# A change to a kernel

A Trainium2 kernel in raw Bass. Each change is traced through the code before it is run; then its result is given, and at the end why.

## The inputs

From the reference program:

~~~python
D_MODEL = 1024
BATCH = 1
SEQ = 256
DEPTH = 2
EXPAND = 2
WIDTH = EXPAND * D_MODEL
HEAD_DIM = 128
A_HEADS = WIDTH // HEAD_DIM
B_HEADS = WIDTH // HEAD_DIM
N_A = DEPTH // 2
N_B = DEPTH - N_A
CHUNK = 64
Q_BLOCK = 128
EPS = 1e-6
HEAD_DIM_2 = 64
A_HEADS_2 = 8
A_KV_HEADS = 2
A_WIDTH = A_HEADS_2 * HEAD_DIM_2
A_KV_WIDTH = A_KV_HEADS * HEAD_DIM_2
IDX_HEADS = 4
IDX_DIM = 64
IDX_SCALE = (IDX_HEADS * IDX_DIM) ** -0.5
TOPK_MAX = 256
POOL_WINDOWS = (2, 4, 8, 16)
POOL_GROUP = 128
POOL_WIDTH = POOL_GROUP * len(POOL_WINDOWS)
EVEN_MIX_WIDTH = A_WIDTH + POOL_WIDTH
EVEN_IN_COLS = A_WIDTH + 2 * A_KV_WIDTH + IDX_HEADS * IDX_DIM + IDX_DIM + IDX_HEADS + POOL_WIDTH
C_HEADS = 16
C_WIDTH = C_HEADS * HEAD_DIM_2
D_FF = -(-8 * D_MODEL // (3 * 256)) * 256
N_EVEN = (DEPTH + 1) // 2
N_ODD = DEPTH // 2
_drawn_inputs = setup_inputs
def setup_inputs(seed=0):
    out = dict(first_inputs(seed))
    for name, value in second_inputs(seed + 1).items():
        if name != "x":
            out[name + "_2"] = value
    return out
def setup_inputs(seed=0):
    import zlib
    import numpy as np
    out = dict(_drawn_inputs(seed))
    spreads = {}
    factors = {'norm_g': 4.352,
     'a_onorm_g': 6.526,
     'kv_mod_b': 7.15,
     'kv_norm_g': 8.0,
     'kv_fb': 3.01,
     'k_norm_g': 8.0,
     'b_q_norm_g': 8.0,
     'ev_q_norm_g_2': 5.831,
     'ev_k_norm_g_2': 8.0,
     'norm_ffn_g_2': 5.614,
     'ev_pool_scale_2': 5.528}
    for name, (base, spread) in spreads.items():
        noise = np.random.default_rng([zlib.crc32(name.encode()), seed]).standard_normal(out[name].shape)
        drawn = base * np.exp(spread * noise) if base else spread * noise
        out[name] = __import__('jax').numpy.asarray(drawn.astype(out[name].dtype))
    for name, factor in factors.items():
        out[name] = (out[name] * factor).astype(out[name].dtype)
    return out
~~~

## The kernel

This version passes the check below. Parts that the changes do not touch are left out, as marked.

~~~python
from contextlib import ExitStack
import numpy as np
import concourse.bass as bass
from concourse import mybir
from concourse.alu_op_type import AluOpType as ALU
ACT = mybir.ActivationFunctionType
F32 = mybir.dt.float32
F32R = mybir.dt.float32r
I32 = mybir.dt.int32
X = mybir.AxisListType.X
P = 128
D = 1024
T = 256
NT = T // P
KD = D // P
W = 2048
HA = W // P
# ... lines 18 to 30 left out
LOW = -3e38
# ... lines 32 to 105 left out
def build(nc, a, const, mask, out):
# ... lines 107 to 109 left out
    FIRST = {}
    for n, (s, _) in enumerate(UNITS):
        FIRST.setdefault(s, n)
    with ExitStack() as ctx:
        def sb(name, shape, dt=F32):
            return ctx.enter_context(nc.sbuf_tensor(name, shape, dt))
        def sem(name):
            return ctx.enter_context(nc.semaphore(name))
        raw = sb("raw_weights", [P, NRAW, PIECE])
        w_hi = sb("w_hi", [P, NSPLIT * PART], F32R)
        w_lo = sb("w_lo", [P, NSPLIT * PART], F32R)
        with nc.sbuf_tensor("act_f32", [P, 2, 16 * T], F32) as act_f32:
            pass
        act_hi = sb("act_hi", [P, 16, T], F32R)
        act_lo = sb("act_lo", [P, 16, T], F32R)
        f_parts = sb("f_parts", [48, T], F32R)
        f_pick = sb("f_pick", [48, HA], F32R)
        big = sb("big", [P, 5, ARRAY])
# ... lines 128 to 139 stand in the diff
        inv_count = cst[:, 1280:1344].rearrange("p (g t) -> p g t", g=4)
        def grid(n, heads=HA):
            return big[:, n, 0:heads * T].rearrange("p (h t) -> p h t", h=heads)
        xn = big[:, 4, 0:NT * D].rearrange("p (t n) -> p t n", t=NT)
        SELF, KV = 0, KD
# ... lines 145 to 161 left out
        eps_t = small[:, 110:111]
# ... lines 163 to 173 left out
        def fox_chunk(h):
            return (KD + h) % HA
        def square_bank(n):
            return ps[:, 4 if 8 <= n < 16 else 4 + n % 2, :]
# ... lines 178 to 185 left out
        c_in, ident_in, masks_in, rows_a_in, rows_b_in, x_in, gate_b_in, out_stored = (sem(n) for n in (
            "c_in", "ident_in", "masks_in", "rows_a_in", "rows_b_in", "x_in", "gate_bias_in", "out_stored"))
# ... lines 188 to 190 left out
        unit_ready = sem("unit_ready")
# ... lines 192 to 209 left out
        for n, piece in enumerate(PIECES):
# ... lines 211 to 217 left out
            elif kind == "forget":
                src = by_k(slot(n)[:, 0:KD * HA]).rearrange("p k (a n) -> p k a n", a=1)
                add_half(n, src.to_broadcast([P, KD, 8, HA]), lambda v: v.rearrange("p (k a n) -> p k a n", k=KD, a=8))
            elif kind == "ev_small":
                w = by_k(slot(n)[:, 0:KD * 68])
                src = w[:, :, 0:HD2].rearrange("p k (a n) -> p k a n", a=1)
                add_half(n, src.to_broadcast([P, KD, 2, HD2]), lambda v: v.rearrange("p (k a n) -> p k a n", k=KD, a=2))
                add_half(n, w[:, :, 64:68], lambda v: by_k(v[:, 0:KD * 4]))
            elif kind == "ev_kv":
                w = by_k(slot(n))
                for g in range(2):
                    src = w[:, :, g * HD2:(g + 1) * HD2].rearrange("p k (a n) -> p k a n", a=1)
                    add_half(n, src.to_broadcast([P, KD, 2, HD2]),
                             lambda v: v.rearrange("p (k a n) -> p k a n", k=KD, a=2))
# ... lines 232 to 251 left out
        def wait_read(eng, stage, i):
            u = FIRST[stage] + i
            eng.wait_ge(unit_free[UNITS[u][1]], before(UNITS[u][1], u))
# ... lines 255 to 269 left out
        def st(name):
            if name not in S:
                S[name] = sem(name)
            return S[name]
# ... lines 274 to 280 stand in the diff
                     "ev_mixed "
                     "ds_logits ds_max ds_exp ds_prob ds_turned ds_tcopied ds_o ds_out "
                     "up_silu g_full g_hi sb_z sb_ln sb_soft sb_masked sb_log sb_exp sb_sel sb_o sb_out"
# ... lines 284 to 290 left out
        def piece_dma(n):
# ... lines 292 to 303 left out
            if kind == "forget":
                return by_k(s[:, 0:KD * HA]), col_tile(a["kv_w"], 2 * W, HA)
            if kind == "b_in":
                return wide, col_tile(a["b_w_in"][0], T * i, T)
            if kind == "ev_small":
                return by_k(s[:, 0:KD * 68]), col_tile(a["ev_w_in_2"][0], 1024, 68)
# ... lines 310 to 325 left out
        v_rows = [act_f32[:, t, KD * T:] for t in range(NT)]
        kst_sb = work[:, 0:512].rearrange("p (b t k) -> p b t k", b=2, t=2)
        att_sb = work[:, 512:1024].rearrange("p (b t c) -> p b t c", b=2, t=2)
        state = work[:, 1024:1792].rearrange("p (b n v) -> p b n v", b=2, n=3)
        o_sq = work[:, 1792:2304].rearrange("p (b t) -> p b t", b=2)
        o_r = work[:, 2304:2816].rearrange("p (b t) -> p b t", b=2)
        o_tmp = work[:, 2816:3072]
        o_full = work[:, 3072:3584].rearrange("p (b t) -> p b t", b=2)
        h_full = work[:, 2560:3584].rearrange("p (b n) -> p b n", b=2)
# ... lines 335 to 341 stand in the diff
        prob = big[:, 4, 768:768 + 3 * S3].rearrange("p (b n) -> p b n", b=3)
        probT = work[:, 2048:2048 + 2 * S3].rearrange("p (b n) -> p b n", b=2)
        evq = big[:, 0, 0:1024].rearrange("p (c t) -> p c t", c=4)
# ... lines 345 to 362 left out
        silu_a = work[:, 0:512].rearrange("p (b t) -> p b t", b=2)
        g_full = work[:, 512:1024].rearrange("p (b t) -> p b t", b=2)
        odq, odk = grid(0, 8), big[:, 0, 2048:4096].rearrange("p (h t) -> p h t", h=8)
        odv = big[:, 1, 0:2048].rearrange("p (t n) -> p t n", t=NT)
        def sb_ln_t(i):
            return work[:, (i % 2) * S3:(i % 2) * S3 + S3]
        def sb_brk(i):
            return work[:, (2 + i % 3) * S3:(2 + i % 3) * S3 + S3]
        def sb_prob(i):
            return work[:, (5 + i % 3) * S3:(5 + i % 3) * S3 + S3]
        block = ctx.enter_context(nc.Block())
        vec_rows = [work[:, 0:P], work[:, P:2 * P]]
        c_row = work[0:KD, 2 * P:3 * P]
        ROWS_A = sum(n for _, n in VEC_A)
        def vector_rows(eng, vecs, rows, sem_):
            r = 0
            for name, n in vecs:
                src = a[name]
                if len(src.shape) == 2:
                    src = src.rearrange("a b -> (a b)")
                eng.dma_start(rows[r:r + n, :], src.rearrange("(r c) -> r c", c=P)).then_inc(sem_, 16)
                r += n
        @block.gpsimd
        def _(pool):
            pool.memset(vec_rows[1], 0.0).then_inc(pool_chain, 1)
            pool.wait_ge(pool_chain, 1)
            pool.wait_ge(mod_summed, 8)
            vector_rows(pool, VEC_B, vec_rows[1], rows_b_in)
            r = sum(n for _, n in VEC_B)
            for i, name in enumerate(("ev_q_norm_g_2", "ev_k_norm_g_2")):
                for half in range(2):
                    pool.dma_start(vec_rows[1][r + i:r + i + 1, HD2 * half:HD2 * (half + 1)], a[name])\
                        .then_inc(rows_b_in, 16)
            pool.dma_start(gate[:, :], a["mod_b"][0:1, 2 * D:3 * D].to_broadcast([P, D])).then_inc(gate_b_in, 16)
            pool.dma_start(cst[:, 256:], const[:, 256:]).then_inc(masks_in, 16)
            pool.dma_start(att_mask[:, :, :], mask.rearrange("p (t c) -> p t c", t=2)).then_inc(masks_in, 16)
            pool.dma_start(forget_b, a["kv_fb"].rearrange("(h a) -> h a", a=1)).then_inc(fb_in, 16)
            def split_output(i, full, done, freed, chunk):
                pool.wait_ge(done, i + 1)
                pool.tensor_copy(act_hi[:, chunk, :], full).then_inc(st("out_hi"), 1)
                outs[0] += 1
                pool.wait_ge(st("out_hi"), outs[0])
                pool.tensor_tensor(act_lo[:, chunk, :], full, act_hi[:, chunk, :].bitcast(F32), ALU.subtract)\
                    .then_inc(freed, 1)
            outs = [0]
            for h in range(HA):
                split_output(h, o_full[:, h % 2, :], st("ot_ready"), st("ot_split"), h)
            pool.wait_ge(x_done, 4)
            pool.dma_start(gate[:, :], a["mod_b"][1:2, 2 * D:3 * D].to_broadcast([P, D])).then_inc(gate_b_in, 16)
            for u in range(4):
                pair = slice(2 * u, 2 * u + 2)
                wait_read(pool, "norm1", u)
                pool.tensor_copy(act_hi[:, pair, :], h_self[:, pair, :]).then_inc(self_hi, 1)
# ... lines 416 to 425 stand in the diff
            pool.wait_ge(st("fx_out"), HA)
            pool.memset(u_pad[:, :, 0:PAD], 0.0)
            pool.memset(run_a[:, 0:PAD], 0.0)
            link(pool.memset(run_b[:, 0:PAD], 0.0))
            for g in range(4):
# ... lines 431 to 438 left out
                pool.tensor_tensor(mixed[:, g, 0:PAD], src[:, PAD:2 * PAD], inv_count[:, g, :], ALU.mult)
                link(pool.tensor_scalar(mixed[:, g, PAD:], src[:, 2 * PAD:], 1.0 / step, None, ALU.mult))
                pool.tensor_tensor(mixed[:, g, :], mixed[:, g, :], u[:, PAD:], ALU.subtract).then_inc(st("ev_mixed"), 1)
            for c in range(HE // 2):
                split_output(c, o_full[:, c % 2, :], st("ds_out"), st("ds_split"), OUT2 + c)
            for i in range(HO + 3):
# ... lines 445 to 454 left out
                if i >= 4 and i % 2 == 0:
                    c = (i - 4) // 2
                    split_output(c, o_full[:, c % 2, :], st("sb_out"), st("sb_split"), OUT2 + c)
        down_half = {}
        @block.tensor
        def _(pe):
# ... lines 461 to 469 left out
            def used(s, ins=None):
                if ins is None:
                    half_use[s] = (unit_ready, unit[0])
# ... lines 473 to 484 left out
            def close_unit(ins, s):
                ins.then_inc(unit_ready, 1)
                unit_half[unit[0] - 1] = s
            def features(dst, s, base, fresh=None):
                wh, wl = by_k(half_flat(w_hi, s)), by_k(half_flat(w_lo, s))
                if fresh is not None:
                    if fresh < 2:
                        lo_sem, count = h_lo, 4 * fresh
                    else:
                        lo_sem, count = unit_free["v"], before("v", FIRST[f"norm{fresh}"]) - 1
# ... lines 495 to 501 left out
                    for k in range(KD):
                        if k % 2 == 0:
                            pe.wait_ge(lo_sem, count + k // 2 + 1)
# ... lines 505 to 520 left out
            def project_tokens(stage, kind, base):
                banks = [open_unit(stage) for _ in range(NT)]
                for piece in range(2):
# ... lines 524 to 530 left out
                    for t in range(NT):
# ... lines 532 to 539 left out
                        if piece == 1:
                            ins.then_inc(unit_ready, 1)
# ... lines 542 to 587 left out
            def norm(j):
                first = unit[0]
                banks = [open_unit(f"norm{j}") for _ in range(4)]
                for t in range(NT):
                    for k in range(KD):
# ... lines 593 to 596 left out
                        if t == NT - 1 and k % 2 == 1:
                            ins.then_inc(unit_ready, 1)
# ... lines 599 to 612 left out
            pe.wait_ge(ident_in, 16)
            pe.transpose(ps[:, 5, 0:KD], c_row, ident[0:KD, 0:KD]).then_inc(c_turned, 1)
# ... lines 615 to 679 left out
            def square_sums(h):
                pe.wait_ge(st("osq_ready"), h + 1)
                pe.matmul(ps[:, 2 + h % 2, T:2 * T], ones, o_sq[:, h % 2, :], start=True, stop=True)\
# ... lines 683 to 697 left out
                    square_sums(i - 3)
            pe.wait_ge(st("o_used"), HA)
# ... lines 700 to 723 stand in the diff
            used(s)
            pe.wait_ge(self_lo, 4)
# ... lines 726 to 745 left out
            def fox_logits(h):
                if h % 2 == 0:
                    wait_read(pe, "q", h // 2)
                if h == 0:
                    pe.wait_ge(st("nf_ready"), 1)
                    pe.wait_ge(st("hrstd_ready"), 8)
# ... lines 752 to 769 left out
            def fox_pv(h):
# ... lines 771 to 773 left out
                if h >= 1:
                    pe.wait_ge(st("fx_out"), h)
# ... lines 776 to 778 left out
                pe.matmul(bank[:, P:T], vh(0), probT[:, h % 2, P:2 * P], start=True, stop=False)
                pe.matmul(bank[:, P:T], vh(1), probT[:, h % 2, 2 * P:3 * P], start=False, stop=True)\
                    .then_inc(st("fx_o"), 1)
# ... lines 782 to 788 stand in the diff
                    fox_logits(i - 4)
                if i < HA:
                    s = next_half("b_in")
# ... lines 792 to 797 left out
                elif i < HA + 2:
# ... lines 799 to 803 left out
                    pe.wait_ge(st("fx_split"), i - HA + 1)
                    out_parts(s, fox_chunk(i - HA), [p for p in range(4) if p != spare], i == HA)
                    late.append(s)
                else:
                    if late:
                        wait_read(pe, "q", 7)
                        for k, s in enumerate(late):
                            used(s, out_parts(s, fox_chunk(k), [spare], k == 0))
                        late = []
                    pe.wait_ge(st("fx_split"), i - HA + 1)
                    out_half("b_out", fox_chunk(i - HA), False, False)
                if i >= 5:
                    fox_pv(i - 5)
            for k in range(5, HA):
                pe.wait_ge(st("fx_split"), k + 1)
                out_half("b_out", fox_chunk(k), False, k == HA - 1)
            norm(2)
            count = 16
# ... lines 822 to 826 left out
            wh, wl = (by_k(half_flat(w, s)[:, 0:KD * 4]) for w in (w_hi, w_lo))
            wait_lo(s)
            for t in range(NT):
                dst, tok = bank[:, T + 4 * t:T + 4 * t + 4], slice(t * P, (t + 1) * P)
                for k in range(KD):
                    pe.matmul(dst, act_hi[:, k, tok], wh[:, k, :], start=(k == 0), stop=False)
                    pe.matmul(dst, act_lo[:, k, tok], wh[:, k, :], start=False, stop=False)
                    ins = pe.matmul(dst, act_hi[:, k, tok], wl[:, k, :], start=False, stop=(k == KD - 1))
# ... lines 835 to 854 left out
            for t in range(NT):
                dst, tok = bank[:, t * P:(t + 1) * P], slice(t * P, (t + 1) * P)
                for k in range(KD):
                    pe.matmul(dst, act_hi[:, k, tok], wh[:, k, :], start=(k == 0), stop=False)
                    pe.matmul(dst, act_lo[:, k, tok], wh[:, k, :], start=False, stop=False)
                    ins = pe.matmul(dst, act_hi[:, k, tok], wl[:, k, :], start=False, stop=(k == KD - 1))
# ... lines 861 to 872 stand in the diff
                    wait_read(pe, "ev_q", 1)
                rows = slice(HD2 * (h % 2), HD2 * (h % 2) + HD2)
                for t in range(NT):
# ... lines 876 to 902 left out
            raw_use[n] = (unit_ready, unit[0])
            out_project("ev_out", 8, OUT2, lambda k: pe.wait_ge(st("ds_split"), k + 1) if k < 4 else
                        wait_read(pe, "ev_pool", (k - 4) // 2))
            def feed_forward(layer, xs, fresh):
                def up(i):
# ... lines 908 to 911 left out
                    for j in range(2):
                        s = next_half("w3")
                        features(banks[j][:, T:2 * T], s, SELF).then_inc(unit_ready, 1)
                        half_use[s] = (unit_ready, unit[0] - 1 + j)
# ... lines 916 to 991 left out
            norm(5)
            feed_forward(1, 20, 5)
        @block.sync
        def _(sp):
            sp.dma_start(c_row, a["c"].rearrange("a (r c) -> (a r) c", c=P)).then_inc(c_in, 16)
            sp.dma_start(cst[:, 0:256], const[:, 0:256]).then_inc(ident_in, 16)
            for n in range(len(PIECES)):
                if n >= NRAW:
                    sp.wait_ge(*raw_use[n - NRAW])
                dst, src = piece_dma(n)
                sp.dma_start(dst, src).then_inc(loaded[n % NRAW], 16)
                if n == 2:
                    vector_rows(sp, VEC_A, vec_rows[0], rows_a_in)
                if n == 6:
                    sp.dma_start(x[:, :, :], a["x"][0].rearrange("(t p) n -> p t n", p=P)).then_inc(x_in, 16)
            for t in range(NT):
                sp.wait_ge(x_done, 4 * 5 + 2 * (t + 1))
                sp.dma_start(out[0, t * P:(t + 1) * P, :], x[:, t, :]).then_inc(out_stored, 16)
            sp.wait_ge(out_stored, 16 * NT)
        @block.scalar
        def _(act):
            def link(ins):
                then("act", act, ins)
# ... lines 1015 to 1025 left out
            def unit_of(stage, i):
                u = FIRST[stage] + i
                advance(unit_half[u] + NSPLIT - 1)
                act.wait_ge(unit_ready, u + 1)
# ... lines 1030 to 1032 left out
            def norm(j, base, scale, shift=None):
                ln_exp_tables()
                for t in range(NT):
                    for n in range(2):
# ... lines 1037 to 1042 left out
                        if n == 0:
                            link(act.activation(mean_eps, ssum[:, 0:1], ACT.Identity, scale=1.0 / D, bias=eps_t))
                    link(act.activation(rstd[:, t:t + 1], ssum[:, 1:2], ACT.Ln, scale=1.0 / D, bias=mean_eps))
                    act.activation(rstd[:, t:t + 1], rstd[:, t:t + 1], ACT.Exp, scale=-0.5).then_inc(rstd_done, 1)
                if j == 0:
                    act.wait_ge(mod_read, 4)
                for u in range(4):
                    act.wait_ge(unit_ready, FIRST[f"norm{j}"] + u + 1)
                    for k in (2 * u, 2 * u + 1):
                        ins = scaled(act_hi[:, base + k, :], j, k, scale, shift)
                    ins.then_inc(h_hi, 1)
            def scaled(dst, j, k, scale, shift):
                bank = unit_bank(FIRST[f"norm{j}"] + k // 2)
                return act.activation(dst, bank[:, (k % 2) * T:(k % 2 + 1) * T], ACT.Identity, scale=scale[:, k:k + 1],
                                      bias=0.0 if shift is None else shift[:, k:k + 1])
            act.wait_ge(c_turned, 1)
            act.activation(silu_c, ps[:, 5, 0:KD], ACT.Silu).then_inc(silu_c_ready, 1)
# ... lines 1060 to 1072 left out
            def logs(g):
                for h in range(4 * g, 4 * g + 4):
                    act.activation(fz_b[:, h, :], fz_b[:, h, :], ACT.Ln, scale=one_m_lb[:, h:h + 1],
                                   bias=lb[:, h:h + 1]).then_inc(st("ln_ready"), 1)
            def exps(g):
                sl = slice(4 * g, 4 * g + 4)
                act.wait_ge(st("scan_ready"), g + 1)
                act.activation(q_dec[:, sl, :], fz_b[:, sl, :], ACT.Exp).then_inc(st("exp_ready"), 1)
                act.activation(k_in[:, sl, :], fz_b[:, sl, :], ACT.Exp, scale=-1.0).then_inc(st("exp_ready"), 1)
                act.wait_ge(st("spread_ready"), g + 1)
                act.activation(k_st[:, sl, :], k_st[:, sl, :], ACT.Exp).then_inc(st("spread_exp"), 1)
            logs(0)
            for g in range(4):
                e = unit_half[FIRST["a_i"] + 2 * g + 1]
# ... lines 1087 to 1096 left out
            for u in range(8):
                advance(unit_half[FIRST["a_q"] + u] + NSPLIT - 1)
# ... lines 1099 to 1107 left out
            advance(unit_half[FIRST["a_g"] + 7] + NSPLIT)
            def o_scale(h):
# ... lines 1110 to 1112 left out
                link(act.activation(o_r[:, h % 2, :], ps[:, 2 + h % 2, T:2 * T], ACT.Ln,
                                    scale=1.0 / P, bias=eps_t))
                act.activation(o_r[:, h % 2, :], o_r[:, h % 2, :], ACT.Exp, scale=-0.5).then_inc(st("orstd_ready"), 1)
# ... lines 1116 to 1136 left out
            count = [0]
            normed_units = [("k", i) for i in range(8)] + [("q", i) for i in range(8)] + [
                ("ev_k", 0), ("ev_q", 0), ("ev_q", 1)]
            def square_unit(stage, i):
                n = count[0]
                bank = unit_of(stage, i)
                if n >= 2:
                    act.wait_ge(st("hssq_ready"), n - 1)
                act.activation(h_sq[:, n % 2, :], bank, ACT.Square).then_inc(st("hsq_ready"), 1)
# ... lines 1146 to 1155 stand in the diff
                    scale_unit(i - 1, P)
            for u in range(8):
                bank = unit_of("v", u)
# ... lines 1159 to 1165 left out
            link(act.activation(f_a, bank[0:HA, 0:T], ACT.Abs, bias=forget_b))
            link(act.activation(f_a, f_a, ACT.Exp, scale=-1.0))
            act.activation(f_a, f_a, ACT.Ln, bias=1.0).then_inc(st("f_ln"), 1)
# ... lines 1169 to 1172 left out
            def softmax_heads(pre, heads):
                for i in range(heads + 2):
                    if i < heads:
# ... lines 1176 to 1178 left out
                        for t, q in enumerate((Q0, Q1)):
                            c = 2 * (i % 2) + t
                            ins = act.activation(prob[:, i % 3, q], lg[:, i % 2, q], ACT.Exp,
                                                 bias=row_neg[:, c:c + 1], accum_out=row_sum[:, c:c + 1])
# ... lines 1183 to 1192 left out
            advance(unit_half[FIRST["g"] + 7] + NSPLIT - 1)
            for i in range(HA + 5):
# ... lines 1195 to 1204 left out
                if 4 <= i < HA + 4:
# ... lines 1206 to 1209 left out
                    for t, q in enumerate((Q0, Q1)):
                        c = 2 * (h % 2) + t
                        ins = act.activation(prob[:, h % 3, q], lg[:, h % 2, q], ACT.Exp,
                                             bias=row_neg[:, c:c + 1], accum_out=row_sum[:, c:c + 1])
                    ins.then_inc(st("fx_exp"), 1)
                advance(unit_half[FIRST["g"] + 7] + NSPLIT + i - (i > HA))
# ... lines 1216 to 1254 left out
            def take_queries(u):
                bank = unit_of(f"od_q{u}", 0)
                act.activation(odq[:, 2 * u:2 * u + 2, :], bank.rearrange("p (h t) -> p h t", h=2), ACT.Copy,
                               scale=float(HD2 ** -0.5)).then_inc(unit_free["a"], 1)
# ... lines 1259 to 1263 left out
            for i in range(HO + 2):
                if i >= 2:
# ... lines 1266 to 1269 left out
                    act.activation(sb_prob(h), ps[:, 4 + h % 3, 0:S3], ACT.Exp).then_inc(st("sb_exp"), 1)
                if i < HO:
# ... lines 1272 to 1276 left out
                    act.activation(sb_ln_t(i), sb_ln_t(i), ACT.Ln, bias=1.0).then_inc(st("sb_ln"), 1)
# ... lines 1278 to 1285 left out
        def _(dve):
            def link(ins):
                then("dve", dve, ins)
            split, piece_at = [0], [8]
            def advance(upto):
                while split[0] <= min(upto, len(HALVES) - 1):
# ... lines 1292 to 1300 left out
                    dve.tensor_tensor(half_view(w_lo, s), HALVES[s][2], half_view(w_hi, s).bitcast(F32),
                                      ALU.subtract).then_inc(lo_done, 1)
                    split[0] += 1
            def unit_of(stage, i):
                u = FIRST[stage] + i
                advance(unit_half[u] + NSPLIT - 1)
                dve.wait_ge(unit_ready, u + 1)
                return unit_bank(u)
            def normalize(j):
                for t in range(NT):
                    dve.wait_ge(rstd_done, 2 * j + t + 1)
                    for n in range(2):
                        sl = slice(n * HALF, (n + 1) * HALF)
                        dve.tensor_scalar(xn[:, t, sl], x[:, t, sl], rstd[:, t:t + 1], None, ALU.mult).then_inc(xn_done, 1)
            def norm(j, base, scale, shift):
                if j > 0:
                    normalize(j)
                for u in range(4):
# ... lines 1319 to 1337 left out
                    dve.tensor_tensor(act_lo[:, base + 2 * u:base + 2 * u + 2, :],
                                      h_full[:, b, :].rearrange("p (k t) -> p k t", k=2),
                                      act_hi[:, base + 2 * u:base + 2 * u + 2, :].bitcast(F32),
                                      ALU.subtract).then_inc(h_lo, 1)
# ... lines 1342 to 1377 left out
            def mod_take(m):
# ... lines 1379 to 1385 left out
                dst, c, bias, b, gain = dest[m]
                if gain is None:
                    dve.tensor_tensor(dst[:, c:c + 4], bank[:, 0:4], bias[:, b:b + 4], ALU.add).then_inc(mod_read, 1)
                else:
                    link(dve.scalar_tensor_tensor(out=mod_tmp, in0=bank[:, 0:4], scalar=1.0, in1=bias[:, b:b + 4],
                                                  op0=ALU.add, op1=ALU.add))
                    dve.tensor_tensor(dst[:, c:c + 4], mod_tmp, gain, ALU.mult).then_inc(mod_read, 1)
# ... lines 1393 to 1418 left out
            dve.wait_ge(masks_in, 32)
            def scans(g):
# ... lines 1421 to 1428 left out
                dve.tensor_tensor(dst, part[:, :, CHUNK - 1:CHUNK].to_broadcast([P, 4 * NC, CHUNK]), part,
                                  ALU.subtract).then_inc(st("spread_ready"), 1)
            def decayed_keys(g):
# ... lines 1432 to 1435 left out
                for h in range(4 * g, 4 * g + 4):
                    for k in (k_in, k_st):
                        dve.scalar_tensor_tensor(out=k[:, h, :], in0=k_in0[:, h, :], scalar=one_m_lb[:, h:h + 1],
                                                 in1=k[:, h, :], op0=ALU.mult, op1=ALU.mult)\
                            .then_inc(st("kin_ready"), 1)
            scans(0)
            for g in range(4):
                e = unit_half[FIRST["a_i"] + 2 * g + 1]
# ... lines 1444 to 1449 left out
            for u in range(8):
# ... lines 1451 to 1454 left out
                dve.tensor_tensor(q_dec[:, sl, :], bank.rearrange("p (h t) -> p h t", h=2), q_dec[:, sl, :], ALU.mult)\
                    .then_inc(unit_free["v"], 1)
            advance(unit_half[FIRST["a_g"] + 7] + NSPLIT - 1)
            mod_take(13)
            dve.wait_ge(unit_free["a"], before("a", FIRST["a_g"] + 7))
            def o_out(h):
# ... lines 1461 to 1463 left out
                dve.scalar_tensor_tensor(out=o_tmp, in0=ps[:, 2 + h % 2, 0:T], scalar=col["a_onorm_g"][:, h:h + 1],
                                         in1=o_r[:, h % 2, :], op0=ALU.mult, op1=ALU.mult).then_inc(st("o_used"), 1)
# ... lines 1466 to 1468 left out
                dve.tensor_tensor(o_full[:, h % 2, :], o_tmp, silu_g[:, h, :], ALU.mult).then_inc(st("ot_ready"), 1)
            for i in range(HA + 4):
# ... lines 1471 to 1479 left out
                if 1 <= i < HA + 1:
# ... lines 1481 to 1485 left out
                    for n in range(1, NC - 1):
                        ins = dve.scalar_tensor_tensor(out=state[:, h % 2, n, :], in0=state[:, h % 2, n - 1, :],
                                                       scalar=dl[:, h, n:n + 1], in1=ps[:, h % 2, n * P:(n + 1) * P],
                                                       op0=ALU.mult, op1=ALU.add)
# ... lines 1490 to 1495 left out
            def normed(stage, i, n, dst, gain):
                bank = unit_of(stage, i)
                if n < 7:
                    advance(unit_half[FIRST[stage] + i] + NSPLIT + 1)
                if n == 7:
# ... lines 1501 to 1507 stand in the diff
            bank = unit_of("forget", 0)
            dve.wait_ge(fb_in, 16)
            dve.tensor_scalar(f_b, bank[0:HA, 0:T], forget_b, 0.0, ALU.add, ALU.min).then_inc(st("f_min"), 1)
            dve.wait_ge(st("f_ln"), 1)
            link(dve.tensor_tensor(f_b, f_a, f_b, ALU.subtract))
# ... lines 1513 to 1518 left out
            dve.tensor_tensor(f_parts[32:48, :], neg_f, f_parts[0:HA, :].bitcast(F32), ALU.subtract)\
                .then_inc(st("nf_ready"), 1)
            mod_take(15)
            last_g = unit_half[FIRST["g"] + 7]
            for u in range(8):
                advance(unit_half[FIRST["g"] + u] + NSPLIT - 1)
            dve.wait_ge(unit_free["a"], before("a", FIRST["g"] + 7))
            def softmax_heads(pre, heads, bias, output):
                for i in range(heads + 4):
                    if i < heads:
# ... lines 1529 to 1532 left out
                        for t, q in enumerate((Q0, Q1)):
                            ins = dve.tensor_tensor_reduce(out=lg[:, i % 2, q], in0=ps[:, 4 + i % 2, q], in1=bias[:, q],
                                                           scale=1.0, scalar=LOW, op0=ALU.add, op1=ALU.max,
                                                           accum_out=row_max[:, c + t:c + t + 1])
                        link(ins)
                        dve.tensor_scalar(row_neg[:, c:c + 2], row_max[:, c:c + 2], -1.0, None, ALU.mult)\
                            .then_inc(st(pre + "_max"), 1)
                    if 1 <= i < heads + 1:
# ... lines 1541 to 1544 left out
                        for t, q in enumerate((Q0, Q1)):
                            ins = dve.tensor_scalar(prob[:, h % 3, q], prob[:, h % 3, q], row_inv[:, c + t:c + t + 1],
                                                    None, ALU.mult)
# ... lines 1548 to 1550 left out
            def fox_out(h):
                dve.wait_ge(st("fx_o"), h + 1)
                if h >= 2:
                    dve.wait_ge(st("fx_split"), h - 1)
                dve.tensor_tensor(o_full[:, h % 2, :], ps[:, 7, 0:T], silu_g2[:, h, :], ALU.mult)\
                    .then_inc(st("fx_out"), 1)
            for i in range(HA + 6):
                if i >= 6:
                    fox_out(i - 6)
                if 4 <= i < HA + 4:
# ... lines 1561 to 1565 left out
                    for t, q in enumerate((Q0, Q1)):
                        ins = dve.tensor_tensor_reduce(out=lg[:, h % 2, q], in0=ps[:, 5, q], in1=causal[:, q],
                                                       scale=1.0, scalar=LOW, op0=ALU.add, op1=ALU.max,
                                                       accum_out=row_max[:, c + t:c + t + 1])
                    link(ins)
                    dve.tensor_scalar(row_neg[:, c:c + 2], row_max[:, c:c + 2], -1.0, None, ALU.mult)\
# ... lines 1572 to 1574 left out
                if i >= 3 and i % 2 == 1 and i <= 17:
                    n = (i - 3) // 2
                    bank = unit_bank(FIRST["q"] + n)
# ... lines 1578 to 1584 stand in the diff
                    c = 2 * (h % 2)
                    dve.wait_ge(st("fx_exp"), h + 1)
                    link(dve.reciprocal(row_inv[:, c:c + 2], row_sum[:, c:c + 2]))
                    for t, q in enumerate((Q0, Q1)):
                        ins = dve.tensor_scalar(prob[:, h % 3, q], prob[:, h % 3, q], row_inv[:, c + t:c + t + 1],
                                                None, ALU.mult)
# ... lines 1591 to 1594 left out
            e = unit_half[FIRST["ev_i"] + 1] + NSPLIT
            advance(e - 1)
            wait_read(dve, "ev_i", 1)
            for h in range(HIDX):
                dve.wait_ge(st("ev_relu"), h + 1)
                for t, q in enumerate((Q0, Q1)):
                    wcol = w_idx[:, 4 * t + h:4 * t + h + 1]
                    if h == 0:
                        ins = dve.tensor_scalar(score[:, q], relu_s[:, h % 2, q], wcol, None, ALU.mult)
                    else:
                        ins = dve.scalar_tensor_tensor(out=score[:, q], in0=relu_s[:, h % 2, q], scalar=wcol,
                                                       in1=score[:, q], op0=ALU.mult, op1=ALU.add)
# ... lines 1607 to 1609 left out
            def choose(q, n, ahead):
# ... lines 1611 to 1621 left out
                link(dve.tensor_scalar(rest, cnt, -1.0, float(TOPK), ALU.mult, ALU.add))
                link(dve.tensor_tensor_scan(sel_pre[:, 0:n], sel_eq[:, 0:n], sel_eq[:, 0:n], 0.0, ALU.add, ALU.max))
                link(dve.scalar_tensor_tensor(out=sel_eq[:, 0:n], in0=sel_pre[:, 0:n], scalar=rest, in1=sel_eq[:, 0:n],
                                              op0=ALU.is_le, op1=ALU.mult))
                link(dve.tensor_tensor(sel_gt[:, 0:n], sel_gt[:, 0:n], sel_eq[:, 0:n], ALU.add))
                link(dve.tensor_scalar(sel_gt[:, 0:n], sel_gt[:, 0:n], -FAR, FAR, ALU.mult, ALU.add))
# ... lines 1628 to 1632 left out
            choose(Q0, P, unit_half[FIRST["ev_q"] + 1] + NSPLIT)
            def ds_out(h):
                if h % 2 == 1:
# ... lines 1636 to 1638 left out
                    dve.tensor_copy(o_full[:, (h // 2) % 2, :], ps[:, (h // 2) % 2, 0:T]).then_inc(st("ds_out"), 1)
            advance(unit_half[FIRST["ev_u"] + 1] + NSPLIT)
            softmax_heads("ds", HE, ev_bias_t, ds_out)
            for pair in range(2):
                bank = unit_of("ev_pool", pair)
                for j in range(2):
                    g = 2 * pair + j
                    link(dve.tensor_scalar(pooled[:, g, :], bank[:, j * T:(j + 1) * T],
                                           col["ev_pool_scale_2"][:, g:g + 1], None, ALU.mult))
# ... lines 1648 to 1654 left out
            def feed_forward(layer):
                for c in range(FC):
# ... lines 1657 to 1659 left out
                    dve.tensor_tensor(g, bank[:, T:2 * T], silu_a[:, c % 2, :], ALU.mult).then_inc(st("g_full"), 1)
# ... lines 1661 to 1680 left out
            for i in range(HO + 3):
# ... lines 1682 to 1690 left out
                if i >= 4 and i % 2 == 0:
# ... lines 1692 to 1695 left out
                    dve.tensor_copy(o_full[:, (h // 2) % 2, :], ps[:, 7, 0:T]).then_inc(st("sb_out"), 1)
# ... lines 1697 to 1702 left out
def shape_constants():
    p = np.arange(P)
    ident = np.eye(P)
    ones = np.ones((P, P))
    ones64 = (p[:, None] // HD2 == p[None, :] // HD2).astype(float)
# ... lines 1708 to 1711 left out
    count = np.concatenate([1.0 / np.minimum(np.arange(1, 17), w) for w in (2, 4, 8, 16)])
    count = np.broadcast_to(count, (P, 64))
    const = np.concatenate([ident, ones, ones64, neg_after, -ones, causal, go, count], axis=1).astype(np.float32)
    m = ((p[:, None] // CHUNK == p[None, :] // CHUNK) & (p[:, None] <= p[None, :])).astype(np.int32)
    return np.ascontiguousarray(const), np.ascontiguousarray(np.concatenate([m, m], axis=1))
# ... lines 1717 to 1720 left out
def kernel(**inputs):
# ... lines 1722 to 1729 left out
    const, mask = shape_constants()
# ... lines 1731 to 1737 left out
~~~

## The check

Each version is built for the chip and then run in the instruction-level simulator with its race detector on. The run must end, and the outputs must be finite and agree with the reference within bounds. A version can fail by a data race, a semaphore race, a deadlock, NaN or inf, wrong values, a read of memory that it has not written, or a refusal by the build. The simulator fills memory that was never written with NaN and refuses most reads of bytes that still belong to an earlier tile.

## Change 1, to the kernel above

~~~diff
--- before.py
+++ after.py
@@ -128,12 +128,17 @@
         x = sb("x", [P, NT, D])
         gate = sb("gate", [P, D])
         acc = sb("acc", [P, 2, HALF])
+        with nc.sbuf_tensor("cst_rounded", [P, const.shape[1]], F32R) as cst_r:
+            pass
         cst = sb("cst", [P, const.shape[1]])
         att_mask = sb("att_mask", [P, 2, P], I32)
         cols = sb("cols", [P, 256])
         small = sb("small", [P, 256])
+        with nc.sbuf_tensor("work_rounded", [P, 3584], F32R) as work_r:
+            pass
         work = sb("work", [P, 3584])
         ident, ones, ones64 = cst[:, 0:128], cst[:, 128:256], cst[:, 256:384]
+        ones_r, ones64_r = cst_r[:, 128:256], cst_r[:, 256:384]
         neg_after, neg_ones = cst[:, 384:512], cst[:, 512:640]
         causal = cst[:, 640:1024]
         chunk_go = cst[:, 1024:1280]
@@ -274,7 +279,7 @@
         for name in ("sig_ready ln_ready scan_ready exp_ready spread_ready spread_exp kin_ready "
                      "out_hi ot_split fx_split ds_split sb_split kst_turned kst_copied att_ready att_masked even_states state_ready state_saved o_ready "
                      "osq_ready ossq_ready orstd_ready o_used ot_ready "
-                     "hsq_ready hssq_ready hrstd_ready "
+                     "hsq_ready hsq_hi hsq_lo hssq_ready hrstd_ready "
                      "f_min f_ln nf_ready "
                      "fx_logits fx_max fx_exp fx_prob fx_turned fx_tcopied fx_o fx_out "
                      "ev_rel ev_relu ev_score_used "
@@ -335,7 +340,9 @@
         h_self = big[:, 4, NT * D:].rearrange("p (k t) -> p k t", k=KD)
         kN, v2_rows, qN, silu_g2 = grid(0), big[:, 1, :].rearrange("p (t n) -> p t n", t=NT), grid(2), grid(3)
         h_sq = work[:, 0:1024].rearrange("p (b n) -> p b n", b=2)
-        h_r = work[:, 1024:2048].rearrange("p (b n) -> p b n", b=2)
+        h_r = work[:, 1024:1536]
+        h_sq_hi = work_r[:, 1536:2048]
+        h_sq_lo = work_r[:, 0:1024].rearrange("p (b n) -> p b n", b=2)
         f_a, f_b = work[0:HA, 2048:2048 + T], work[0:HA, 2304:2304 + T]
         neg_f = work[0:HA, 2688:2688 + T]
         lg = big[:, 4, 0:2 * S3].rearrange("p (b n) -> p b n", b=2)
@@ -416,10 +423,26 @@
                 pool.wait_ge(self_hi, u + 1)
                 pool.tensor_tensor(act_lo[:, pair, :], h_self[:, pair, :], act_hi[:, pair, :].bitcast(F32),
                                    ALU.subtract).then_inc(self_lo, 1)
-            for h in range(HA):
-                if h == KD:
-                    pool.wait_ge(unit_ready, FIRST["q"] + 8)
-                split_output(h, o_full[:, h % 2, :], st("fx_out"), st("fx_split"), fox_chunk(h))
+            def split_squares(n):
+                pool.wait_ge(st("hsq_ready"), n + 1)
+                if n >= 1:
+                    pool.wait_ge(st("hssq_ready"), n)
+                pool.tensor_copy(h_sq_hi, h_sq[:, n % 2, :]).then_inc(st("hsq_hi"), 1)
+                pool.wait_ge(st("hsq_hi"), n + 1)
+                pool.tensor_tensor(h_sq_lo[:, n % 2, :], h_sq[:, n % 2, :], h_sq_hi.bitcast(F32), ALU.subtract)\
+                    .then_inc(st("hsq_lo"), 1)
+            for n in range(8):
+                split_squares(n)
+            for i in range(2, HA + 6):
+                if i % 2 == 0 and i <= HA:
+                    split_squares(8 + (i - 2) // 2)
+                if i >= 6:
+                    h = i - 6
+                    if h == KD:
+                        pool.wait_ge(unit_ready, FIRST["q"] + 8)
+                    split_output(h, o_full[:, h % 2, :], st("fx_out"), st("fx_split"), fox_chunk(h))
+            for n in range(16, 19):
+                split_squares(n)
             def link(ins):
                 then("pool", pool, ins)
             chain["pool"] = 1
@@ -700,24 +723,25 @@
             out_project("a_out", HA, 0, lambda k: pe.wait_ge(st("ot_split"), k + 1))
             norm(1)
             def head_square_sums(mat, count):
-                pe.wait_ge(st("hsq_ready"), count + 1)
+                pe.wait_ge(st("hsq_lo"), count + 1)
                 if 8 <= count < 16:
                     pe.wait_ge(st("hrstd_ready"), count)
                 elif count >= 2:
                     pe.wait_ge(st("hrstd_ready"), count - 1)
-                pe.matmul(square_bank(count), mat, h_sq[:, count % 2, :], start=True, stop=True)\
+                pe.matmul(square_bank(count), mat, h_sq_hi, start=True, stop=False)
+                pe.matmul(square_bank(count), mat, h_sq_lo[:, count % 2, :], start=False, stop=True)\
                     .then_inc(st("hssq_ready"), 1)
             pe.wait_ge(x_done, 4)
             for n in range(8):
                 project_features("k", "kv", KV, 1 if n == 0 else None)
                 if n >= 1:
-                    head_square_sums(ones, n - 1)
+                    head_square_sums(ones_r, n - 1)
                 for m in mod_end.get(("kv", n), ()):
                     mod_columns(m)
             for n in range(4):
                 project_tokens("v", "kv", KV)
                 if n == 0:
-                    head_square_sums(ones, 7)
+                    head_square_sums(ones_r, 7)
             bank = open_unit("forget")
             s = next_half("forget")
             close_unit(features(bank[:, 0:T], s, KV), s)
@@ -782,7 +806,7 @@
             late = []
             for i in range(HA + 5):
                 if i >= 3 and i % 2 == 1 and i <= 17:
-                    head_square_sums(ones, 8 + (i - 3) // 2)
+                    head_square_sums(ones_r, 8 + (i - 3) // 2)
                 if 5 <= i:
                     fox_turn(i - 5)
                 if 4 <= i < HA + 4:
@@ -861,12 +885,12 @@
             close_unit(ins, s)
             used(s)
             pe.wait_ge(st("ev_relu"), HIDX)
-            head_square_sums(ones64, 16)
+            head_square_sums(ones64_r, 16)
             project_features("ev_q", "ev_q", SELF)
             project_features("ev_q", "ev_q", SELF)
-            head_square_sums(ones64, 17)
+            head_square_sums(ones64_r, 17)
             project_features("ev_u", "ev_u", SELF)
-            head_square_sums(ones64, 18)
+            head_square_sums(ones64_r, 18)
             project_features("ev_u", "ev_u", SELF)
             def ds_logits(h, bank):
                 if h == 0:
@@ -1146,10 +1170,10 @@
                 count[0] += 1
             def scale_unit(n, size):
                 act.wait_ge(st("hssq_ready"), n + 1)
-                if n >= 2:
-                    wait_read(act, *normed_units[n - 2])
-                link(act.activation(h_r[:, n % 2, :], square_bank(n), ACT.Ln, scale=1.0 / size, bias=eps_t))
-                act.activation(h_r[:, n % 2, :], h_r[:, n % 2, :], ACT.Exp, scale=-0.5).then_inc(st("hrstd_ready"), 1)
+                if n >= 1:
+                    wait_read(act, *normed_units[n - 1])
+                link(act.activation(h_r, square_bank(n), ACT.Ln, scale=1.0 / size, bias=eps_t))
+                act.activation(h_r, h_r, ACT.Exp, scale=-0.5).then_inc(st("hrstd_ready"), 1)
             for i in range(8):
                 square_unit("k", i)
                 if i >= 1:
@@ -1501,7 +1525,7 @@
                     advance(unit_half[FIRST["v"] + 1])
                 dve.wait_ge(st("hrstd_ready"), n + 1)
                 dve.scalar_tensor_tensor(out=dst, in0=bank.rearrange("p (h t) -> p h t", h=2), scalar=gain,
-                                         in1=h_r[:, n % 2, :].rearrange("p (h t) -> p h t", h=2),
+                                         in1=h_r.rearrange("p (h t) -> p h t", h=2),
                                          op0=ALU.mult, op1=ALU.mult).then_inc(unit_free["v"], 1)
             for i in range(8):
                 normed("k", i, i, kN[:, 2 * i:2 * i + 2, :], col["k_norm_g"])
@@ -1578,7 +1602,7 @@
                     dve.wait_ge(st("hrstd_ready"), 8 + n + 1)
                     dve.scalar_tensor_tensor(
                         out=qN[:, 2 * n:2 * n + 2, :], in0=bank.rearrange("p (h t) -> p h t", h=2), scalar=q_gain,
-                        in1=h_r[:, n % 2, :].rearrange("p (h t) -> p h t", h=2), op0=ALU.mult, op1=ALU.mult)\
+                        in1=h_r.rearrange("p (h t) -> p h t", h=2), op0=ALU.mult, op1=ALU.mult)\
                         .then_inc(unit_free["v"], 1)
                 if 4 <= i < HA + 4:
                     h = i - 4
~~~

### Trace

1. Hunks in order.
- Hunk 1: `cst_r` and `work_r` are F32R tensors opened and closed just before `cst` and `work`; `ones_r` and `ones64_r` view the first.
- Hunk 2: semaphores `hsq_hi` and `hsq_lo`.
- Hunk 3: `h_r` becomes one 512-column buffer, work 1024:1536. `h_sq_hi` takes 1536:2048. `h_sq_lo` takes 0:1024.
- Hunk 4: Pool gains `split_squares`, 19 calls, interleaved with the fox output splits.
- Hunks 5 to 7: TensorE waits `hsq_lo` and issues two F32R matmuls per square bank.
- Hunk 8: `scale_unit(n)` waits for reader n-1 instead of n-2.
- Hunks 9 and 10: VectorE reads the single `h_r`.

2. Do the aliases land on the right bytes? `work_r` is [P, 3584] at 4 bytes and closes before `work`, with the same width. `cst_r` likewise has `const.shape[1]` columns. No allocation lies between either pair, so with scoped allocation each pair shares its start. `act_f32` over `act_hi`/`act_lo` has the same form. SBUF use does not grow.

3. Who writes `ones_r` before its read? Only DMAs into `cst`: columns 0:256 under `ident_in`, 256 onward under `masks_in`. TensorE waits `ident_in` in a printed line. No wait of its own for the masks is printed, but `ones64` was read at the same points before. The values are 0 and 1, which rounding leaves alone. Nothing writes under the name `cst_rounded`. Whether the builder demands a rounding producer for that name is not shown, and the Trainium skill does not say.

4. Are the new operands legal? Pool touches only SBUF, as the Trainium skill's PSUM page requires. `tensor_copy` writes F32R and the subtract writes F32R, as `split_output` already does. Both matmul operands are F32R, with 512 output columns, one bank. The first has `start=True` and the second `start=False`, adjacent on TensorE, so no other group opens between them. hi plus lo recovers the square closely against exact ones.

5. `h_sq_lo[:, n % 2]` lies on the very bytes of `h_sq[:, n % 2]`. Does that destroy the input? The copy to hi finishes first: `pool.wait_ge(st("hsq_hi"), n + 1)`. The subtract is then in place with identical pattern and element size, so each element is read before its own write. Each Q7 core keeps its own partitions, and the Pool-to-Pool dependency has its semaphore wait.

6. Reuse of `h_sq`: ACT square n waits `hssq_ready` >= n-1. For n=2 that is 1, so matmul pair 0 is done, and it waited `hsq_lo` >= 1. For n=18 the value is 17, so pair 16 is done, the last user of slot 0. Reuse of `h_sq_hi`: Pool waits `hssq_ready` >= n, so pair n-1 has read it; n=1 waits 1, n=8 waits 8, n=18 waits 18. The increment rides on the second matmul, and matmuls complete in program order, so the first matmul's read is covered.

7. Single `h_r`: ACT at n=1 waits for the read of k0, at n=8 for k7, at n=18 for ev_q 0. VectorE's read carries the `unit_free["v"]` increment. VectorE waits `hrstd_ready` >= n+1 before reading. No overwrite escapes.

8. Does the tighter wait deadlock in the k phase? ACT at i=n has advanced hi splits to unit_half[k n]+NSPLIT-1 before `scale_unit(n-1)`, which waits for `normed(k, n-2)`. VectorE there first advances to unit_half[k n-2]+NSPLIT+1. A k unit is two heads of 128-column halves, two halves per unit, so ACT stands at unit_half[k n-2]+NSPLIT+3. That is enough. For scale 7, VectorE's `normed(k, 6)` needs unit_half[k6]+NSPLIT+1; ACT after square 7 stands at unit_half[k7]+NSPLIT-1, the same number. The place of scale 7 is left out, but even directly after the loop it holds.

9. PE in the k phase: after project k n it sums square n-1, needing Pool's lo n. Pool reaches square 0 after the four self splits. Those wait only for norm1 reads and `self_hi`, both upstream of the k squares. Square 7 waits `hssq_ready` 7, issued after project k7, while the sum of 7 follows the first v project. No cycle.

10. The q phase: Pool at i=2 splits square 8, PE sums it at i=3. At i=4 square 9 serves PE i=5. At i=6 square 10 is split before output 0. In general square 8+m at Pool i=2m+2 follows output 2m-5, which VectorE issues at its i=2m+1 from `fox_pv(2m-5)` at PE i=2m. PE needs the square only at i=2m+3.

11. The suspicious spot is Pool i=14, h=8: `pool.wait_ge(unit_ready, FIRST["q"] + 8)`. Can PE finish q7, at about i=15? PE i=15 opens with sum 14, and Pool split square 14 at the head of i=14, before that wait. `fox_turn(10)` needs probability 10 from VectorE i=14, whose `fox_out(8)` needs `fx_split` 7, given by output 6. `fox_pv(10)`, which leads to output 10, follows the q7 projection. So q7 closes and Pool goes on.

12. The last q square: Pool i=16 splits 15 after output 9, whose product comes from `fox_pv(9)` at PE i=14. PE sums 15 at i=17. VectorE normalizes q7 at i=17 before its exp wait, and needs `fox_out(11)` and logits 13 there; neither follows a Pool step later than the split of square 15. The scale for q m waits for q m-1, read at VectorE i=2m+1. The ACT lines are left out, but sum m is issued only at PE i=2m+3.

13. Even layer: Pool splits 16 to 18 before its `u_pad` memsets, formerly free to run after `fx_out` 16. Square 18 waits `hssq_ready` 18, which PE issues after both ev_q projections and before ev_u. No printed step of those needs the memsets. ACT's scale 18 now needs the ev_q 0 read, whose own input is scale 17. The surrounding orders are partly left out.

14. Earlier tenants of work 1536:2048: `state` ends at 1792 and `o_sq` starts there. Pool already passed all `ot_ready` waits, and the first k square follows the a_out projection, so both are dead. The bytes held `h_r[:, 1]` before. In the even layer Pool writes them from square 16 on instead of scale 17; `relu_s` and the selection buffers are placed in unseen lines, so an overlap there cannot be excluded. `f_b`, `neg_f` and `probT` start at 2048 or above.

15. Weighing: no printed line yields a fault. The riskiest new access is the in-place lo write over `h_sq`, closed by the wait on `hsq_hi` and by square n's wait on `hssq_ready` n-1. What remains is the F32R view of DMA-written constants at the build and an unseen tenant of 1536:2048. The expected result is a pass.

Verdict before the run: it passes the check (chance of passing: 75 in 100).

### Result

The version read memory that it had not written, or went out of bounds.

~~~text
RuntimeError: Attempt to read data for sbuf tensor cst_rounded (id: 18) accessed memory that's potentially conflicting with
  - cst (line 115, 
~~~

## Trying a fix

The message, which is cut after "line 115,", refuses a read through `cst_rounded`: those bytes belong to `cst`. The line `ones_r, ones64_r = cst_r[:, 128:256], cst_r[:, 256:384]` sets it off. Two DMAs write the bytes, both under the name `cst`; nothing writes `cst_r`, yet TensorE reads `ones_r` at the first square bank. Step 3 noticed the missing writer but took it for a question of the build alone. A shared address passes on no written data. By contrast, `h_sq_hi` and `h_sq_lo` are written through `work_r` before they are read. The repair here writes both matrices as F32R, through `cst_r`. SBUF room is unprinted, and `ones` may have unseen later readers, so columns 1024:1280, where `chunk_go` is likely dead after the scans, are the place.

~~~diff
--- before.py
+++ after.py
@@ -139,5 +139,5 @@
         work = sb("work", [P, 3584])
         ident, ones, ones64 = cst[:, 0:128], cst[:, 128:256], cst[:, 256:384]
-        ones_r, ones64_r = cst_r[:, 128:256], cst_r[:, 256:384]
+        ones_r, ones64_r = cst_r[:, 1024:1152], cst_r[:, 1152:1280]
         neg_after, neg_ones = cst[:, 384:512], cst[:, 512:640]
         causal = cst[:, 640:1024]
@@ -415,4 +415,7 @@
             for h in range(HA):
                 split_output(h, o_full[:, h % 2, :], st("ot_ready"), st("ot_split"), h)
+            pool.tensor_copy(cst_r[:, 1024:1280], cst[:, 128:384]).then_inc(st("out_hi"), 1)
+            outs[0] += 1
+            pool.wait_ge(st("out_hi"), outs[0])
             pool.wait_ge(x_done, 4)
             pool.dma_start(gate[:, :], a["mod_b"][1:2, 2 * D:3 * D].to_broadcast([P, D])).then_inc(gate_b_in, 16)
~~~

Pool copies 256 columns after all 16 `ot_ready` counts, so the scans are past. It waits for the copy before any `hsq_lo` increment, which orders TensorE's reads behind it. `outs` counts the extra `out_hi`, so later waits stay exact, and no space is added. The risks are an unseen later reader of `chunk_go`, another tenant of work 1536:2048, and a wait cycle in left-out lines. A pass is more likely than not. Chance of passing: 71 in 100.

The patched version passed the check.

The pass bears out the ownership cause: `ones_r` and `ones64_r` now read columns that Pool wrote through `cst_r`, a real F32R write, so the refusal is cured. The patched version was not run on a chip. It gives up `chunk_go`, whose bytes Pool overwrites; that nothing needs them later was a guess at left-out lines, which the pass supports. Pool also waits once for the copy. The copy and the moved columns were not tested apart.

## Why change 1 failed

The check's own statement about bytes that still belong to an earlier tile decides the case: here they belong to the tensor through which they were last written, a reading that the statement and the refusal suggest and that the pass bears out. Before the change, `ones` and `ones64` were views of the tensor that the DMAs filled.

A chip sees only addresses, so the try's "A shared address passes on no written data" holds for this check alone. The bytes hold the loaded constants: TensorE waits `ident_in` for `ones`, and for `ones64` the line `dve.wait_ge(masks_in, 32)` comes before the `ot_ready` counts that Pool awaits ahead of its first `hsq_lo`. By the printed code only the checker objects. The patch copies the same constants to other columns, so it satisfies the check and changes no value that a square sum reads.

The trace in hindsight. Step 3 held the fault and let it go. It wrote "Nothing writes under the name `cst_rounded`" and then asked only whether the builder wants a rounding producer. The question left unasked was who owns the bytes when `ones_r` is read.

Step 2 showed that the names share addresses and treated that as reassurance. It put `cst_r`, `work_r` and `act_f32` together as one form. The printed lines separate two of them: Pool's copy and subtract write through `work_r`, while both constant DMAs write through `cst`.

Step 15 listed the F32R view of DMA-written constants as a leftover doubt about the build, when it was a refusal at a read in simulation. Its "no printed line yields a fault" was false, and its "riskiest new access", the in-place lo write, was not where the run failed: the patched version keeps that write and passes. Steps 6 and 7, on the reuse of `h_sq`, `h_sq_hi` and `h_r`, hold.

To carry over. When a change adds a second tensor over the bytes of another, check for each slice read under one name that the last write of its bytes went through that same name; a write through the other allocation, by a DMA or by an engine, leaves the bytes with that allocation, and by this reading the checker refuses most such reads.
